# A change to a kernel

A Trainium2 kernel in raw Bass. Each change is traced through the code before it is run; then its result is given, and at the end why.

## The inputs

From the reference program:

~~~python
D_MODEL = 2048
BATCH = 1
SEQ = 256
DEPTH = 1
N_MIXERS = 4
HEAD_DIM = 128
N_HEADS = D_MODEL // HEAD_DIM
Q_BLOCK = 128
EPS = 1e-6
FOX_FGATE_BIAS = 2.0
MLA_Q_RANK = 512
MLA_KV_RANK = 512
MLA_NOPE = 128
MLA_ROPE = 64
MLA_V = 128
ROPE_THETA = 10000.0
SGU_CHUNK = 128
SGU_WIDTH = D_MODEL
SGU_GROUP_DIM = 128
SGU_GROUPS = SGU_WIDTH // SGU_GROUP_DIM
D_FF = 5632
CONV_WIDTH = 3
CHUNK = 64
HG_HEADS = 8
HG_DK = 128
HG_DV = 128
HG_WIDTH = HG_HEADS * HG_DV
AT_HEADS = 16
AT_DH = 64
AT_WIDTH = AT_HEADS * AT_DH
LEFT_CHUNKS = 8
BAND = (LEFT_CHUNKS + 1) * CHUNK
REL_CLIP = 256
N_REL = 2 * REL_CLIP + 1
D_FF_2 = 4 * D_MODEL
N_BRANCH = 2
D_IN = 4 * HG_WIDTH + 3 * AT_WIDTH + N_BRANCH * D_MODEL
SPLIT_POINTS = (HG_WIDTH, 2 * HG_WIDTH, 3 * HG_WIDTH, 4 * HG_WIDTH,
                4 * HG_WIDTH + AT_WIDTH, 4 * HG_WIDTH + 2 * AT_WIDTH, 4 * HG_WIDTH + 3 * AT_WIDTH)
_drawn_inputs = setup_inputs
def setup_inputs(seed=0):
    out = dict(first_inputs(seed))
    for name, value in second_inputs(seed + 1).items():
        if name != "x":
            out[name + "_2"] = value
    return out
def setup_inputs(seed=0):
    import zlib
    import numpy as np
    out = dict(_drawn_inputs(seed))
    spreads = {}
    factors = {'ffn_conv_b': 7.111,
     'hg_norm_w_2': 25.502,
     'rel_bias_2': 24.554,
     'norm_mix_w_2': 6.469,
     'norm_mlp_w_2': 16.437,
     'norm_final_w_2': 7.393}
    for name, (base, spread) in spreads.items():
        noise = np.random.default_rng([zlib.crc32(name.encode()), seed]).standard_normal(out[name].shape)
        drawn = base * np.exp(spread * noise) if base else spread * noise
        out[name] = __import__('jax').numpy.asarray(drawn.astype(out[name].dtype))
    for name, factor in factors.items():
        out[name] = (out[name] * factor).astype(out[name].dtype)
    return out
~~~

## The kernel

This version passes the check below. Parts that the changes do not touch are left out, as marked.

~~~python
from contextlib import ExitStack
import numpy as np
import concourse.bass as bass
from concourse import mybir
ALU = mybir.AluOpType
ACT = mybir.ActivationFunctionType
AX_X, AX_XY = mybir.AxisListType.X, mybir.AxisListType.XY
F32 = mybir.dt.float32
F32R = mybir.dt.float32r
U8 = mybir.dt.uint8
P = 128
T = 256
TT = T // P
D = 2048
KT = D // P
# ... lines 16 to 18 left out
JT = CW // P
RING = 4
AHEAD = RING - 1
SLOT_K = 2
# ... lines 23 to 25 left out
GROUPS = FOX_H // JT
# ... lines 27 to 33 left out
REL = 256
# ... lines 35 to 37 left out
C_ID, C_CAUSAL, C_BAND, C_END = 0, 128, 384, 640
# ... lines 39 to 68 left out
def build_program(nc, a, out):
    with ExitStack() as ctx:
        def sb(name, shape, dt=F32):
            return ctx.enter_context(nc.sbuf_tensor(name, shape, dt))
        def sem(name):
            return ctx.enter_context(nc.semaphore(name))
# ... lines 75 to 78 left out
        B_hi, B_lo = sb("B_hi", [P, KT, T], F32R), sb("B_lo", [P, KT, T], F32R)
# ... lines 80 to 83 left out
        gain = sb("gain", [P, G_END])
        conv = sb("conv", [P, 4, 2 * D_FF // P])
        hg_gain = sb("hg_gain", [P, P])
        pT = sb("pT", [P, 2, 3 * P])
# ... lines 88 to 90 left out
        ident = const[:, C_ID:C_ID + P]
# ... lines 92 to 111 left out
        acc = ctx.enter_context(nc.psum_tensor("acc", [P, 8, CW], F32))
        BK = [(0, 1), (2, 3), (4, 5), (6, 7)]
        D1_BANKS, D1_TURN, D1_LAST = [BK[2], BK[3], BK[2], BK[3]], [BK[0], BK[3], BK[1], BK[0]], [BK[3], BK[0], BK[1], BK[3]]
        D2_BANKS, D2_LAST = [BK[1], BK[2], BK[3], BK[1]], [BK[0], BK[2], BK[3], BK[1]]
# ... lines 116 to 121 stand in the diff
        ident_in, const_in, tab_in, f_kept = sem("ident_in"), sem("const_in"), sem("tab_in"), sem("f_kept")
        x_early, w_early, mix_in, mix_turned = sem("x_early"), sem("w_early"), sem("mix_in"), sem("mix_turned")
# ... lines 124 to 134 left out
        turned, turn_act, turn_dve = sem("turned"), sem("turn_act"), sem("turn_dve")
        squares, sums, rstd_ready = sem("squares"), sem("sums"), sem("rstd_ready")
        z1_out, res1_out, up1_out, down1_out = sem("z1_out"), sem("res1_out"), sem("up1_out"), sem("down1_out")
# ... lines 138 to 152 left out
        probs_turned, probs_kept, mixed = sem("probs_turned"), sem("probs_kept"), sem("mixed")
        mixed_hi, mixed_lo = sem("mixed_hi"), sem("mixed_lo")
        gate_sig, gated, last_gate = sem("gate_sig"), sem("gated"), sem("last_gate")
        filled, zeros = sem("filled"), sem("zeros")
        lv_ready, lv_done, lv_kept = sem("lv_ready"), sem("lv_done"), sem("lv_kept")
# ... lines 158 to 182 left out
        TN_X, TN_RES1, TN_VALUE, TN_DOWN1 = 0, 4, 8, 9
        TN_HG = TN_DOWN1 + 4
        TN_MERGE, TN_RES2, TN_FFN2 = TN_HG + 6, TN_HG + 10, TN_HG + 14
        def tn_hg(g, k):
            return TN_HG + (g * 2 + k if k < 2 else 4 + g)
        BY_BLOCK = [TN_RES1 + m for m in range(3)] + [TN_HG + n for n in range(6)] + [TN_MERGE + n for n in range(3)] + [TN_RES2 + n for n in range(3)]
# ... lines 189 to 198 left out
        HG_AT, HG_Q = [23, 58], [15, 55]
        AT_AT = [99, 141]
# ... lines 201 to 213 left out
        def at_steps(p):
            steps = []
# ... lines 216 to 224 left out
        def fox_steps(p, last=False):
            begun = (3, 5, 7, 9)
            after = {"mix": 4, "turn_p": 2, "score": 0, "turn_qk": -1} if last else \
                    {"mix": 5, "turn_p": 2, "score": 0, "turn_qk": -2}
            return [(kind, j) for kind in ("mix", "turn_p", "score", "turn_qk") for j in range(JT)
                    if p == begun[j] + after[kind]]
        stage_q, stage_k = unit(0), unit(1)
        v_sb, sq_sb = unit(2), unit(3)
# ... lines 233 to 257 left out
        h_q, h_k, run, rest = unit(4), unit(5), unit(6), unit(7)
# ... lines 259 to 278 left out
            return u.rearrange("p (a m q) -> p m a q", a=4, m=JT * TT)
        def as_quads(u):
# ... lines 281 to 292 stand in the diff
        def _(sp):
            x = a["x"].rearrange("b (t p) d -> p (b t) d", p=P)
            def load(R, p, w, row, col, wait=True):
# ... lines 296 to 298 left out
                src = w[row:row + SLOT_K * P, bass.ds(col, CW)].rearrange("(k p) n -> p k n", p=P)
                sp.dma_start(raw[:, ring, :].rearrange("p (k n) -> p k n", k=SLOT_K), src).then_inc(landed[ring], 16)
# ... lines 301 to 377 left out
        def _(pe):
            def gemm(R, p, hi, lo, kp, banks, first, last, late=None, half=None):
                pe.wait_ge(w_lo_ready, RING * R + p + 1)
                ring = p % RING
                for t in range(TT):
                    if late and t == 1:
                        pe.wait_ge(*late)
                    for kk in range(SLOT_K):
                        kt = kp * SLOT_K + kk
# ... lines 387 to 394 left out
            def turn(src, n):
                pe.wait_ge(turn_act, n)
                pe.wait_ge(turn_dve, n)
# ... lines 398 to 403 stand in the diff
            def chunk_of_resid(c):
                return lambda t, j: resid[:, t, c * CW + j * P:c * CW + (j + 1) * P]
            def turn_pair(j0, done):
                for j in (j0, j0 + 1):
                    for t in range(TT):
                        m = pe.transpose(acc[:, 4 + j, t * P:(t + 1) * P], chunk_of_resid(0)(t, j), ident)
# ... lines 410 to 416 left out
            def wait_high(kt):
                c, j = divmod(kt, JT)
                pe.wait_ge(*((turn_act, c + 1) if j == JT - 1 else (early_hi, (JT - 1) * c + j + 1)))
            def wait_low(kt):
                c, j = divmod(kt, JT)
                pe.wait_ge(*((turn_dve, c + 1) if j == JT - 1 else (early_lo, (JT - 1) * c + j + 1)))
            def early_products(x, w, p, kk, start=False):
                kt = p * SLOT_K + kk
# ... lines 425 to 493 left out
            def cumulate():
# ... lines 495 to 497 left out
                pe.matmul(acc[0:FOX_H, 7, P:T], logf[:, 1, :], until[:, 0:P], start=False, stop=True).then_inc(cum_turned, 1)
# ... lines 499 to 519 left out
            def fox_step(kind, g, j):
                n = JT * g + j
                if kind == "score":
                    pe.wait_ge(qk_kept, n + 1)
                    scores(n, qT, kT)
                if kind == "turn_p":
# ... lines 526 to 536 stand in the diff
                        first_steps(p)
                    else:
                        for kind, j in fox_steps(p):
                            fox_step(kind, g - 1, j)
# ... lines 541 to 558 left out
            for p, (c, k) in enumerate(OUT1):
# ... lines 560 to 568 left out
                if p == 0:
                    pe.wait_ge(mixed_lo, FOX_H - JT)
                if p in (12, 14):
                    pe.wait_ge(mixed_lo, FOX_H - (14 - p))
                gemm(R2, p, B_hi, B_lo, k, BK[c % 2], k == 0, k == SPC - 1, late)
            def ups1(R, i, first=False):
                for p in range(2 * SPC):
                    c, s = divmod(p, SPC)
                    if first:
                        if p == 0:
# ... lines 579 to 585 stand in the diff
                        pe.wait_ge(up1_out, 2 * i - 1 + p // SPC)
                    gemm(R, p, A_hi, A_lo, s, BK[c], s == 0, s == SPC - 1)
            def downs(R, p0, banks, free, ready, steps=None, operand=(C_hi, C_lo)):
# ... lines 589 to 603 left out
            def last_value(q):
                if q == 2:
                    pe.wait_ge(up1_out, 2 * FFN1)
                    turn(halves(up_q), TN_VALUE)
            def down1_steps(q):
                if q == 1:
                    pe.wait_ge(gated, FFN1 + 1)
# ... lines 611 to 617 stand in the diff
            downs(R4 - 2, 0, D1_LAST, [(down1_out, 4 * FFN1 - 6), (down1_out, 4 * FFN1 - 4), (down1_out, 4 * FFN1 - 5), (down1_out, 4 * FFN1 - 3)], (gated, FFN1),
                  down1_steps, (B_hi, B_lo))
            def level(g, k):
                n = (LEVELS + 1) * g + k
                o = turn_ps if k % 2 == 0 else pair3
                pe.wait_ge(lv_ready, n + 1)
                if k >= 2:
                    pe.wait_ge(lv_kept, n - 1)
                elif k == 0:
                    pe.wait_ge(turn_dve, tn_hg(g, 1) + 1)
# ... lines 628 to 663 left out
            def at_step(kind, g, j):
                n = FOX_H + 8 * g + j
                pair = FOX_H + 4 * g + j // 2
                if kind == "score":
                    pe.wait_ge(qk_kept, pair + 1)
                    if j % 2 == 0:
                        pair_scores(n)
                if kind == "turn_p":
                    turn_probs(n, j % 2)
                if kind == "mix" and j % 2 == 1:
                    pe.wait_ge(probs_kept, n + 1)
                    pe.wait_ge(z2_out, 8 + 6 * g + 3)
                    pe.wait_ge(mixed_lo, pair)
                    heads = [(slice(u * AT_D, (u + 1) * AT_D), (j - 1 + u) * AT_D) for u in range(2)]
                    for c, (v_at, first, last) in enumerate([(0, True, True), (0, True, False), (CW, False, True)]):
                        t = slice(min(c, 1) * P, min(c, 1) * P + P)
                        for u, (r, d) in enumerate(heads):
                            m = pe.matmul(acc[r, 5, t], v2[:, v_at + d:v_at + d + AT_D], pT[:, u, c * P:(c + 1) * P],
                                          start=first, stop=last)
                    m.then_inc(mixed, 2)
            for p in range(Z2 * SPC):
# ... lines 685 to 691 stand in the diff
                    if kind == "level":
                        level(g, k)
                    if kind == "mix":
# ... lines 695 to 699 left out
                if p in (0, 2, 4, 6):
                    pe.wait_ge(turn_dve, TN_DOWN1 + p // 2 + 1)
# ... lines 702 to 705 left out
            for p in range(NCH * SPC):
                n, s = divmod(p, SPC)
                if p == 0:
                    pe.wait_ge(z2_out, Z2 - 1)
                    pe.wait_ge(turn_dve, TN_HG + 6)
                if p == H:
                    pe.wait_ge(z2_out, Z2)
                    pe.wait_ge(mixed_lo, FOX_H + AT_H // 2)
                if s % H == 0 and n:
                    pe.wait_ge(merge_read, 2 * n - 1 + s // H)
                gemm(R5, p, B_hi, B_lo, s, BK[s // H], s % H == 0, s % H == H - 1)
            for p in range(NCH * SPC):
# ... lines 718 to 724 stand in the diff
                    if n < 2:
                        pe.wait_ge(merge_read, 2 * NCH - 1 + n)
# ... lines 727 to 729 left out
            def ups2(R, i, first=False):
                for p in range(SPC):
                    if first:
                        if p == 0:
# ... lines 734 to 740 stand in the diff
                        pe.wait_ge(up2_out, i)
                    gemm(R, p, B_hi, B_lo, p, BK[3 if first else 0], p == 0, p == SPC - 1)
# ... lines 743 to 753 left out
            def last_downs():
# ... lines 755 to 759 left out
                def tile_products(t, q, out, part=slice(0, CW // 2)):
                    ts = slice(t * P, (t + 1) * P)
                    for kk in range(SLOT_K):
                        wh, wl = (in_turn(w[:, q % RING, kk * CW:(kk + 1) * CW])[:, part, :] for w in (w_hi, w_lo))
                        kt, last = q % 2 * SLOT_K + kk, q % 2 == 1 and kk == SLOT_K - 1
# ... lines 765 to 780 left out
        def _(act):
            chain = Chain(act, act_self)
            def split(R, p):
# ... lines 784 to 787 left out
                act.activation(w_hi[:, q % RING, :], raw[:, q % RING, :], ACT.Copy).then_inc(w_hi_ready, 1)
            def evacuate(dst, banks, scale, after, done, func=ACT.Copy, half=None, first=None, blocks=False):
                for t in range(TT):
# ... lines 791 to 796 left out
                    else:
                        m = act.activation(halved(dst[:, t * CW:(t + 1) * CW]), in_order(acc[:, banks[t], :]), func,
                                           scale=scale[:, t:t + 1])
# ... lines 800 to 802 left out
            def evacuate_blocks(dst, t, bank, scale, func=ACT.Copy):
                for h in range(2):
                    src = in_order(acc[:, bank, :])[:, h, :].rearrange("p (j b q) -> p j b q", j=JT // 2, b=4)
                    m = act.activation(by_block(dst, t)[:, h * JT // 2:(h + 1) * JT // 2], src, func, scale=scale[:, t:t + 1])
                return m
            def square(k, c):
                act.wait_ge(squares, NCH * k + c)
                for t in range(TT):
                    m = act.activation(junk[:, :], resid[:, t, c * CW:(c + 1) * CW], ACT.Square, scale=D ** -0.5,
                                       accum_out=ssq[:, t * NCH + c:t * NCH + c + 1])
                    if t < TT - 1:
                        chain.link(m)
                m.then_inc(squares, 1)
# ... lines 816 to 826 stand in the diff
                act.wait_ge(half_back, 64 * (nth + 1))
                if g is not None:
                    for j in range(JT):
                        v = src.rearrange("p (a j e) -> p j a e", a=4, j=JT)[:, j]
                        m = act.activation(v, v, ACT.Copy, scale=gain[:, g + kt + j:g + kt + j + 1])
                    chain.link(m)
                act.activation(in_tokens(hi[:, kt:kt + JT, :]), from_quads(src), ACT.Copy).then_inc(turn_act, 1)
            def softmax(n, buf):
                act.wait_ge(masked, n + 1)
                for t in range(TT):
                    v = prob[:, buf, t * P:t * P + (t + 1) * P]
                    m = act.activation(v, v, ACT.Exp, scale=-1.0, bias=least[:, 2 * buf + t:2 * buf + t + 1],
                                       accum_out=psums[:, 2 * buf + t:2 * buf + t + 1])
                m.then_inc(exped, 1)
            def keep_probs(n, u=0):
# ... lines 842 to 850 stand in the diff
            def early_operand(j):
                return act.activation(A_hi[:, j, :], acc[:, 4 + j, 0:T], ACT.Copy,
                                      scale=gain[:, G_MIX + j:G_MIX + j + 1])
            def x_operand(c):
                act.wait_ge(turned, c + 1)
                for j in range(JT):
                    kt = c * JT + j
                    act.activation(A_hi[:, kt, :], turn_ps[:, j * T:(j + 1) * T], ACT.Copy,
                                   scale=gain[:, G_MIX + kt:G_MIX + kt + 1]).then_inc(
# ... lines 860 to 870 left out
            act.wait_ge(turned, 1)
            early_operand(2).then_inc(early_hi, 1)
            early_operand(3).then_inc(turn_act, 1)
# ... lines 874 to 877 left out
            def keep_tabs():
# ... lines 879 to 882 left out
                act.activation(fq_scale, gain[:, G_FQ:G_FQ + 1], ACT.Copy, scale=-float(P) ** -0.5).then_inc(tabs_kept, 1)
            def first_steps(p):
# ... lines 885 to 894 left out
                if p == 6:
                    act.wait_ge(f_in, 32)
                    act.activation(fw_hi, fw_raw.rearrange("p (k n) -> p k n", k=KT), ACT.Copy).then_inc(f_hi, 1)
# ... lines 898 to 904 left out
                if p == 9:
                    act.wait_ge(f_turned, 1)
                    act.activation(f_lin, acc[0:2 * FOX_H, 6, 0:T], ACT.Copy).then_inc(f_kept, 1)
# ... lines 908 to 931 left out
            def fox_step(kind, g, j):
                n = JT * g + j
                if kind == "turn_qk":
                    act.wait_ge(qk_back, 128 * (g + 1))
                    act.wait_ge(scored, n)
                    act.activation(tokens(qT), of_quads(fox_q, j), ACT.Copy, scale=fq_scale)
                    act.activation(tokens(kT), of_quads(fox_k, j), ACT.Copy,
                                   scale=gain[:, G_FK:G_FK + 1]).then_inc(qk_kept, 1)
                if kind == "score":
                    softmax(n, j % 2)
# ... lines 942 to 948 stand in the diff
                    if first:
                        first_steps(p)
                    else:
                        if isinstance(g, int) and p in (0, 2, 4):
                            spread_gates(1 + p // 2)
                        for kind, j in fox_steps(p):
                            fox_step(kind, g - 1, j)
                    c, s = divmod(p, SPC)
                    if s == SPC - 1:
                        if not first:
                            act.wait_ge(*((mixed, JT * g) if c == 2 else (qk_block, 2 * g - 1 + c)))
                        evacuate((stage_q, stage_k, v_sb)[c], BK[c % 2], rstd, RING * R + p + 1, z1_out,
# ... lines 961 to 976 left out
            def flatten(n, first=False):
# ... lines 978 to 980 left out
                act.activation(up_f.rearrange("p (m a q) -> p m a q", m=JT * TT, a=4), from_quads(up_t),
                               ACT.Copy).then_inc(up1_flat, 1)
            def conv_tap(i, half, src, dst, done):
                for j in range(JT):
                    col = JT * i + j + half * (D_FF // P)
                    m = act.activation(dst[:, j * T:(j + 1) * T], src[:, j * T:(j + 1) * T], ACT.Identity,
                                       scale=conv[:, 2, bass.ds(col, 1)], bias=conv[:, 3, bass.ds(col, 1)])
# ... lines 988 to 1071 left out
            def keep_z2(c):
                after = RING * R4 + SPC * (c + 1)
                banks = BK[c % 2]
                if c < 8:
                    g, k = divmod(c, 4)
                    if k < 2 and g:
                        act.wait_ge(half_block, BY_BLOCK.index(tn_hg(0, k)) + 1)
# ... lines 1079 to 1083 left out
                    if k == 3:
                        act.wait_ge(turn_dve, tn_hg(g, 1) + 1)
                        act.wait_ge(z2_out, c + 1)
                        act.activation(unit(14), h_g, ACT.Sigmoid).then_inc(hg_sig, 1)
                elif 8 <= c < 11 or 14 <= c < 17:
# ... lines 1089 to 1091 left out
                    if k < 2:
                        act.wait_ge(*((qk_block, 2 * GROUPS + 1 + k) if g else (half_block, BY_BLOCK.index(tn_hg(1, 1)) + 1)))
                        evacuate((stage_q, stage_k)[k], banks, rstd, after, z2_out, blocks=True)
                    else:
                        act.wait_ge(*((mixed, FOX_H + 8) if g else (turn_dve, tn_hg(1, 1) + 1)))
                        evacuate(v2, banks, rstd, after, z2_out)
                else:
                    if c == 11:
                        act.wait_ge(hg_normed, 2)
                    if c == 12:
                        act.wait_ge(half_sent, 16 * (BY_BLOCK.index(tn_hg(1, 2)) + 1))
                    if c == 13:
                        act.wait_ge(turn_dve, TN_HG + 6)
# ... lines 1105 to 1109 left out
            def at_step(kind, g, j):
                n = FOX_H + 8 * g + j
                pair = FOX_H + 4 * g + j // 2
                if kind == "turn_qk":
                    act.wait_ge(qk_back, 128 * (GROUPS + g + 1))
                    act.wait_ge(scored, n)
                    act.wait_ge(lv_done, 2 * (LEVELS + 1))
                    act.activation(tokens(q2T), of_quads(at_q, j // 2), ACT.Copy, scale=-float(AT_D) ** -0.5)
                    act.activation(tokens(k2T), of_quads(at_k, j // 2), ACT.Copy).then_inc(qk_kept, 1)
                if kind == "score":
                    softmax(n, j % 2)
                if kind == "turn_p":
                    keep_probs(n, j % 2)
# ... lines 1123 to 1128 stand in the diff
                    square(2, 3)
                    act.wait_ge(rstd_ready, 3)
                if p == AT_AT[0] - 3:
                    act.activation(small[:, 128:129], eps[:, 0:1], ACT.Exp)
                step = hg_step(p)
                if step:
                    g, kind, k = step
                    if kind in ("turn_q", "turn_f"):
                        f = kind == "turn_f"
                        act.wait_ge(half_back, 64 * (BY_BLOCK.index(tn_hg(g, f)) + 1))
                        act.wait_ge(turn_dve, tn_hg(g, f))
# ... lines 1140 to 1142 left out
                        act.activation(as_quads(unit(14)), from_quads(hg_t), ACT.Sigmoid).then_inc(turn_act, 1)
                    if kind == "mix":
                        act.wait_ge(hg_mixed, g + 1)
                        act.wait_ge(hg_gated, g + 1)
                        act.activation(unit(14), pair3, ACT.Square, scale=P ** -0.5).then_inc(hg_square, 1)
# ... lines 1148 to 1154 stand in the diff
                split(R5, p)
                n, s = divmod(p, SPC)
                if n in (2, 3) and s == 1:
                    operand_back(TN_MERGE + n - 2, block_t, A_hi, (n - 2) * JT)
# ... lines 1159 to 1176 left out
            def up2_operand(i, hi):
                act.wait_ge(up2_back, 64 * (i + 1))
                act.activation(in_tokens(hi[:, 0:JT, :]), from_quads(block_t), ACT.Copy).then_inc(up2_hi, 1)
# ... lines 1180 to 1231 left out
            def inverse_root_seed(t):
                act.wait_ge(sums, 4 + t + 1)
                act.activation(half_root[:, t:t + 1], ssum[:, t:t + 1], ACT.Sqrt, scale=0.25).then_inc(last_root, 1)
# ... lines 1235 to 1240 left out
            def scale_tile(t):
                act.wait_ge(last_rstd, t + 1)
                act.wait_ge(gained, 2)
                for c in range(2):
                    v = resid[:, t, c * CW:(c + 1) * CW]
                    act.activation(v, v, ACT.Copy, scale=rstd[:, t:t + 1]).then_inc(scaled_act, 1)
# ... lines 1247 to 1259 left out
        def _(dve):
            chain = Chain(dve, dve_self)
            f32 = lambda ap: ap.bitcast(F32)
            def split(R, p):
                q = p + AHEAD
                dve.wait_ge(w_hi_ready, RING * R + q + 1)
                dve.tensor_tensor(w_lo[:, q % RING, :], raw[:, q % RING, :], f32(w_hi[:, q % RING, :]),
                                  ALU.subtract).then_inc(w_lo_ready, 1)
# ... lines 1268 to 1280 stand in the diff
                dve.tensor_tensor(in_tokens(lo[:, kt:kt + JT, :]), from_quads(src), f32(in_tokens(hi[:, kt:kt + JT, :])),
                                  ALU.subtract).then_inc(turn_dve, 1)
            def half_blocks(n, x, src, ready):
                nth = BY_BLOCK.index(n)
                dve.wait_ge(*ready)
                if nth:
                    dve.wait_ge(half_sent, 16 * nth)
# ... lines 1288 to 1290 left out
            def chunk_of_resid(c):
                return lambda t: resid[:, t, c * CW:(c + 1) * CW]
            def flat(v):
                return v.rearrange("p k t -> p (k t)")
# ... lines 1295 to 1307 left out
            def mask_only(n, buf, added, bank=6):
                dve.wait_ge(scored, n + 1)
                dve.memset(wait_slot, 0.0)
                for t in range(TT):
                    v = slice(t * P, t * P + (t + 1) * P)
                    m = dve.tensor_tensor_reduce(
                        out=prob[:, buf, v], in0=acc[:, bank, v], in1=added(t),
                        scale=1.0, scalar=3e38, op0=ALU.add, op1=ALU.min,
                        accum_out=least[:, 2 * buf + t:2 * buf + t + 1])
                m.then_inc(masked, 1)
            def normalise(n, buf):
                dve.wait_ge(exped, n + 1)
                chain.link(dve.reciprocal(precip[:, 2 * buf:2 * buf + 2], psums[:, 2 * buf:2 * buf + 2]))
                for t in range(TT):
# ... lines 1322 to 1330 stand in the diff
                    out=A_lo[:, j, :], in0=acc[:, 4 + j, 0:T], scalar=gain[:, G_MIX + j:G_MIX + j + 1],
                    in1=f32(A_hi[:, j, :]), op0=ALU.mult, op1=ALU.subtract)
            def early_split(kk):
                v = slice(kk * CW, (kk + 1) * CW)
                dve.wait_ge((w0_hi, w_hi_ready)[kk], 1)
                return dve.tensor_tensor(w_lo[:, 0, v], raw[:, 0, v], f32(w_hi[:, 0, v]), ALU.subtract)
            def x_operand(c):
                for j in range(JT):
                    kt = c * JT + j
                    if j % 2 == 0:
                        dve.wait_ge(*((turn_act, c + 1) if j else (early_hi, (JT - 1) * c + 2)))
                    dve.scalar_tensor_tensor(
                        out=A_lo[:, kt, :], in0=turn_ps[:, j * T:(j + 1) * T], scalar=gain[:, G_MIX + kt:G_MIX + kt + 1],
                        in1=f32(A_hi[:, kt, :]), op0=ALU.mult, op1=ALU.subtract).then_inc(
# ... lines 1345 to 1351 left out
            early_operand(3).then_inc(turn_dve, 1)
# ... lines 1353 to 1355 left out
            def first_steps(p):
# ... lines 1357 to 1360 left out
                if p == 6:
                    dve.wait_ge(f_hi, 1)
                    dve.tensor_tensor(fw_lo, fw_raw.rearrange("p (k n) -> p k n", k=KT), f32(fw_hi),
                                      ALU.subtract).then_inc(f_lo, 1)
                lb0, lb1 = gain[:, G_LB:G_LB + HG_H], gain[:, G_LB + HG_H:G_LB + 2 * HG_H]
                if p == 7:
# ... lines 1367 to 1369 left out
                    dve.tensor_tensor(lb_tmp[:, 8:16], lb1, lb_tmp[:, 16:24], ALU.subtract).then_inc(lb_shift, 1)
# ... lines 1371 to 1389 left out
                if p == 13:
                    dve.wait_ge(f_log, 1)
                    dve.scalar_tensor_tensor(out=logf, in0=f_logit.rearrange("p (t h) -> p t h", t=TT), scalar=0.0,
                                             in1=f_abs.rearrange("p (t h) -> p t h", t=TT),
                                             op0=ALU.min, op1=ALU.subtract).then_inc(log_f, 1)
                if p == 2 * SPC:
                    dve.wait_ge(const_in, 16)
                    dve.wait_ge(cum_turned, 1)
                    dve.tensor_copy(cum, acc[0:FOX_H, 7, 0:T]).then_inc(cum_kept, 1)
            def blocked_heads(u):
                return u.rearrange("p (b m q) -> p b m q", b=4, m=2 * JT)
            def head_squares(u, nth):
                dve.wait_ge(z1_out, nth)
# ... lines 1403 to 1406 left out
            def head_norm(u, nth):
                dve.wait_ge(head_rstd, nth)
# ... lines 1409 to 1413 left out
            def mask_gates(g):
                dve.wait_ge(gate_in[g], 16)
                v = gates[:, g * JT:(g + 1) * JT, 0:3:2, :]
                mask = const[:, C_CAUSAL + P:C_CAUSAL + 2 * P].unsqueeze(1).unsqueeze(1).to_broadcast([P, JT, 2, P])
                chain.link(dve.tensor_tensor(v, v, mask, ALU.add))
            def fox_step(kind, g, j):
                n = JT * g + j
# ... lines 1421 to 1427 stand in the diff
                    if first:
                        first_steps(p)
                    else:
                        if p == 0 and g == 1:
                            dve.wait_ge(levels_made, 1)
                            mask_gates(0)
                        if p in (10, 14, 18) and g == 1:
                            mask_gates(p // 4 - 1)
                        for kind, j in fox_steps(p):
                            fox_step(kind, g - 1, j)
                    if p == SPC + 3:
                        head_squares(stage_q, 3 * g + 1)
                    if p == SPC + 5:
                        head_norm(stage_q, 2 * g + 1)
# ... lines 1442 to 1444 left out
                        qk_blocks(fox_x, stage_q, 2 * g + 1)
# ... lines 1446 to 1567 left out
            def half_low(half):
                dve.wait_ge(gated_hi, FFN1 + half)
                k = slice(2 * half, 2 * half + 2)
                dve.tensor_tensor(flat(B_lo[:, k, :]), u_T[:, half * CW:(half + 1) * CW], f32(flat(B_hi[:, k, :])),
                                  ALU.subtract).then_inc(gated, 1)
# ... lines 1573 to 1589 left out
            def make_level(g, k):
# ... lines 1591 to 1596 left out
                dve.tensor_tensor(z[:, :, 1, :], q[:, :, 1, :], r[:, :, 1, :], ALU.mult).then_inc(lv_ready, 1)
# ... lines 1598 to 1616 left out
            for p in range(Z2 * SPC):
# ... lines 1618 to 1621 left out
                if p == 2:
                    operand(TN_DOWN1 + 3, A_hi, A_lo, 3 * JT, G_MIX2)
                    sum_squares(2)
# ... lines 1625 to 1630 stand in the diff
                    if kind == "turn_q":
                        dve.wait_ge(turn_act, tn_hg(g, 0) + 1)
                        if g:
                            dve.wait_ge(lv_done, LEVELS + 1)
# ... lines 1635 to 1641 stand in the diff
                            v = slice(j * T, (j + 1) * T)
                            m = dve.tensor_scalar(run[:, v], unit(14)[:, v], one_lb[:, h:h + 1], lbnd[:, h:h + 1],
                                                  ALU.mult, ALU.add)
                        chain.link(m)
                        scale = float(P) ** -0.5
                        dve.tensor_scalar(h_k, run, -scale, scale, ALU.mult, ALU.add).then_inc(turn_dve, 1)
                        dve.wait_ge(lv_ready, (LEVELS + 1) * g + 1)
                        dve.wait_ge(turn_dve, tn_hg(g, 1) + 1)
# ... lines 1650 to 1657 left out
                for g, b in enumerate(HG_AT):
# ... lines 1659 to 1668 left out
                    for k in range(2):
                        if p == SPC * (4 * g + k + 1) + 1:
                            u = (stage_q, stage_k)[k]
                            half_blocks(tn_hg(g, k), hg_x, lambda t: u[:, t * CW:(t + 1) * CW], (z2_out, 4 * g + k + 1))
                    if p == 4 * SPC * (g + 1):
                        dve.wait_ge(hg_sig, g + 1)
                        chain.link(dve.tensor_tensor(h_g, h_g, unit(14), ALU.mult))
# ... lines 1676 to 1682 stand in the diff
                        m = dve.tensor_tensor(biased, mask, rel_rows[:, :, ::-1], ALU.subtract)
                        m.then_inc(bias_made, 1)
                        dve.wait_ge(bias_made, g + 1)
                for g, c in enumerate((8, 14)):
                    for k in range(2):
                        if p == SPC * (c + k + 1) + 1:
                            nth = 2 * (GROUPS + g) + k
# ... lines 1690 to 1698 left out
            for p in range(NCH * SPC):
# ... lines 1700 to 1705 left out
                if s % H == H - 1:
# ... lines 1707 to 1709 left out
                    if k == 0 and n:
                        dve.wait_ge(half_block, BY_BLOCK.index(TN_MERGE + n - 1) + 1)
# ... lines 1712 to 1715 left out
                    if k == 1:
                        dve.wait_ge(merge_read, 2 * n + 2)
                        dve.tensor_tensor(stage_q, stage_q, stage_k, ALU.add).then_inc(merged_out, 1)
# ... lines 1719 to 1815 left out
        def _(pool):
# ... lines 1817 to 1858 left out
            def half_send(n, x):
                nth = BY_BLOCK.index(n)
# ... lines 1861 to 1867 left out
            def half_bring(n, dst, free):
                nth = BY_BLOCK.index(n)
# ... lines 1870 to 1894 left out
            def load_bias(g):
                rel = a["rel"]
                src = bass.AP(tensor=rel.tensor, offset=rel[8 * g:8 * g + 1, REL - P + 1:REL - P + 2].offset,
# ... lines 1898 to 1975 left out
~~~

## The check

Each version is built for the chip and then run in the instruction-level simulator with its race detector on. The run must end, and the outputs must be finite and agree with the reference within bounds. A version can fail by a data race, a semaphore race, a deadlock, NaN or inf, wrong values, a read of memory that it has not written, or a refusal by the build. The simulator fills memory that was never written with NaN and refuses most reads of bytes that still belong to an earlier tile.

## Change 1, to the kernel above

~~~diff
--- before.py
+++ after.py
@@ -116,6 +116,7 @@
         LAST_BANK = (D2_LAST[3][1], D2_LAST[0][0])
         turn_ps = acc[:, 4:6, :].rearrange("p b c -> p (b c)")
         pair3 = acc[:, 6:8, :].rearrange("p b c -> p (b c)")
+        turn_halves = acc[:, 4:6, :].rearrange("p h (m q) -> p m h q", q=P // 2)
         landed = [sem(f"landed{i}") for i in range(RING)]
         w_hi_ready, w_lo_ready, slot_done = sem("w_hi_ready"), sem("w_lo_ready"), sem("slot_done")
         x_in = [sem(f"x_in{c}") for c in range(NCH)]
@@ -281,12 +282,16 @@
             return u.rearrange("p (m a q) -> p m a q", m=JT * TT, a=4)
         def in_tokens(v):
             return v.rearrange("p k (t a q) -> p (k t) a q", t=TT, a=4)
+        def row_halves(v):
+            return v.rearrange("p k (t h q) -> p (k t) h q", t=TT, h=2)
         def in_turn(w):
             return w.rearrange("p (h n) -> p n h", h=2)
         def columns(o):
             return o.rearrange("p (n h) -> p n h", h=2)
         def in_order(o):
             return o.rearrange("p (n h) -> p h n", h=2)
+        def mix_out(j):
+            return acc[:, 5, j % 2 * T:j % 2 * T + T]
         def halved(v):
             return v.rearrange("p (h n) -> p h n", h=2)
         @block.sync
@@ -398,6 +403,15 @@
                 for j in range(JT):
                     for t in range(TT):
                         m = pe.transpose(turn_ps[:, j * T + t * P:j * T + (t + 1) * P], src(t, j), ident)
+                m.then_inc(turned, 1)
+            def turn_in_halves(src, n):
+                pe.wait_ge(turn_act, n)
+                pe.wait_ge(turn_dve, n)
+                for j in range(JT):
+                    for t in range(TT):
+                        for h in range(2):
+                            r = slice(h * P // 2, (h + 1) * P // 2)
+                            m = pe.transpose(turn_halves[:, j * TT + t, h, :], src(t, j)[r, :], ident[r, r])
                 m.then_inc(turned, 1)
             def halves(u):
                 return lambda t, j: u[:, t * CW + j * P:t * CW + (j + 1) * P]
@@ -526,11 +540,11 @@
                     turn_probs(n, j % 2)
                 if kind == "mix":
                     pe.wait_ge(probs_kept, n + 1)
-                    pe.wait_ge(mixed_lo, n)
+                    pe.wait_ge(mixed_lo, n - 1 if j > 1 else n)
                     pe.wait_ge(z1_out, 3 * g + 3)
-                    v = halves(v_sb)
-                    pe.matmul(acc[:, 5, 0:T], v(0, j), pT[:, 0, 0:T], start=True, stop=False)
-                    pe.matmul(acc[:, 5, P:T], v(1, j), pT[:, 0, T:T + P], start=False, stop=True).then_inc(mixed, 1)
+                    v, o = halves(v_sb), mix_out(j)
+                    pe.matmul(o, v(0, j), pT[:, 0, 0:T], start=True, stop=False)
+                    pe.matmul(o[:, P:T], v(1, j), pT[:, 0, T:T + P], start=False, stop=True).then_inc(mixed, 1)
             def fox_pass(R, g, first=False):
                 for p in range(3 * SPC):
                     if first:
@@ -579,7 +593,7 @@
                             pe.wait_ge(res1_out, 3)
                         if p == 2:
                             pe.wait_ge(res1_out, 4)
-                            turn(chunk_of_resid(3), TN_RES1)
+                            turn_in_halves(chunk_of_resid(3), TN_RES1)
                         if p in (0, 2, 4, 6):
                             pe.wait_ge(turn_dve, TN_RES1 + p // 2 + 1)
                     elif p % SPC == 0:
@@ -611,7 +625,7 @@
                 if q >= 3 and q % 2 == 1:
                     m = (q - 3) // 2
                     pe.wait_ge(down1_out, 4 * (FFN1 - 1) + m + 1)
-                    turn(chunk_of_resid(m), TN_DOWN1 + m)
+                    turn_in_halves(chunk_of_resid(m), TN_DOWN1 + m)
             with pe.Fori(1, FFN1 - 1) as i:
                 pass1(R3 + U1 + B3 * (i - 1), i)
             pass1(R4 - 2 - B3, FFN1 - 1, D1_TURN, last_value)
@@ -685,7 +699,7 @@
                 c, s = divmod(p, SPC)
                 if p == 2:
                     pe.wait_ge(down1_out, 4 * FFN1)
-                    turn(chunk_of_resid(3), TN_DOWN1 + 3)
+                    turn_in_halves(chunk_of_resid(3), TN_DOWN1 + 3)
                 step = hg_step(p)
                 if step:
                     g, kind, k = step
@@ -718,7 +732,7 @@
                 n, s = divmod(p, SPC)
                 if p == 3:
                     pe.wait_ge(merged_out, NCH)
-                    turn(halves(stage_q), TN_MERGE)
+                    turn_in_halves(halves(stage_q), TN_MERGE)
                 if p in (0, 2, 4, 6):
                     pe.wait_ge(turn_dve, TN_MERGE + p // 2 + 1)
                 if s == 0:
@@ -734,7 +748,7 @@
                             pe.wait_ge(res2_out, 3)
                         if p == 2:
                             pe.wait_ge(res2_out, 4)
-                            turn(chunk_of_resid(3), TN_RES2)
+                            turn_in_halves(chunk_of_resid(3), TN_RES2)
                         if p in (0, 2, 4, 6):
                             pe.wait_ge(turn_dve, TN_RES2 + p // 2 + 1)
                     elif p == 0 and not isinstance(i, int):
@@ -816,11 +830,11 @@
             def operand(n, hi, kt, g=None):
                 act.wait_ge(turned, on_pe(n + 1))
                 if g is None:
-                    m = act.activation(hi[:, kt:kt + JT, :].rearrange("p k t -> p (k t)"), turn_ps, ACT.Copy)
+                    m = act.activation(row_halves(hi[:, kt:kt + JT, :]), turn_halves, ACT.Copy)
                 else:
                     for j in range(JT):
-                        m = act.activation(hi[:, kt + j, :], turn_ps[:, j * T:(j + 1) * T], ACT.Copy,
-                                           scale=gain[:, g + kt + j:g + kt + j + 1])
+                        m = act.activation(row_halves(hi[:, kt + j:kt + j + 1, :]), turn_halves[:, TT * j:TT * (j + 1)],
+                                           ACT.Copy, scale=gain[:, g + kt + j:g + kt + j + 1])
                 m.then_inc(turn_act, 1)
             def operand_back(n, src, hi, kt, g=None):
                 nth = BY_BLOCK.index(n)
@@ -842,9 +856,9 @@
                 act.wait_ge(probs_turned, n + 1)
                 act.wait_ge(mixed, n - u)
                 act.activation(pT[:, u, :], acc[:, 7, 0:3 * P], ACT.Copy).then_inc(probs_kept, 1)
-            def keep_mix(n, nth, dst):
+            def keep_mix(n, nth, dst, j=0):
                 act.wait_ge(mixed, n + 1)
-                act.activation(dst, acc[:, 5, 0:T].unsqueeze(1), ACT.Copy).then_inc(mixed_hi, 1)
+                act.activation(dst, mix_out(j).unsqueeze(1), ACT.Copy).then_inc(mixed_hi, 1)
             act.dma_start(ident, a["const"][:, C_ID:C_ID + P]).then_inc(ident_in, 16)
             act.wait_ge(mix_turned, 1)
             chain.link(act.activation(gain[:, G_MIX:G_MIX + KT], acc[:, 3, 0:KT], ACT.Copy))
@@ -942,7 +956,7 @@
                 if kind == "turn_p":
                     keep_probs(n)
                 if kind == "mix":
-                    keep_mix(n, n, B_hi[:, bass.ds(n, 1), :])
+                    keep_mix(n, n, B_hi[:, bass.ds(n, 1), :], j)
             def fox_pass(R, g, first=False):
                 for p in range(3 * SPC):
                     split(R, p)
@@ -1123,6 +1137,8 @@
                 if kind == "mix" and j % 2 == 1:
                     keep_mix(n, pair, B_hi[:, pair - 8:pair - 7, :])
             for p in range(Z2 * SPC):
+                if p in [b - 1 for b in AT_AT]:
+                    at_step("turn_qk", AT_AT.index(p + 1), 0)
                 split(R4, p)
                 if p == 2:
                     operand(TN_DOWN1 + 3, A_hi, 3 * JT, G_MIX2)
@@ -1148,7 +1164,8 @@
                     if kind == "turn_y":
                         operand_back(tn_hg(g, 2), y_t[g], B_hi, g * JT)
                 for kind, g, j in at_steps(p):
-                    at_step(kind, g, j)
+                    if kind != "turn_qk" or j:
+                        at_step(kind, g, j)
                 if p % SPC == SPC - 1:
                     keep_z2(p // SPC)
             for p in range(NCH * SPC):
@@ -1268,13 +1285,16 @@
             def operand(n, hi, lo, kt, g=None):
                 dve.wait_ge(turn_act, n + 1)
                 if g is None:
-                    m = dve.tensor_tensor(flat(lo[:, kt:kt + JT, :]), turn_ps, f32(flat(hi[:, kt:kt + JT, :])), ALU.subtract)
+                    k = slice(kt, kt + JT)
+                    m = dve.tensor_tensor(row_halves(lo[:, k, :]), turn_halves, f32(row_halves(hi[:, k, :])), ALU.subtract)
                 else:
-                    for j in range(JT):
-                        m = dve.scalar_tensor_tensor(
-                            out=lo[:, kt + j, :], in0=turn_ps[:, j * T:(j + 1) * T],
-                            scalar=gain[:, g + kt + j:g + kt + j + 1], in1=f32(hi[:, kt + j, :]),
+                    for m in range(JT * TT):
+                        j = m // TT
+                        lo_m, hi_m = (row_halves(u[:, kt:kt + JT, :])[:, m] for u in (lo, hi))
+                        last = dve.scalar_tensor_tensor(
+                            out=lo_m, in0=turn_halves[:, m], scalar=gain[:, g + kt + j:g + kt + j + 1], in1=f32(hi_m),
                             op0=ALU.mult, op1=ALU.subtract)
+                    m = last
                 m.then_inc(turn_dve, 1)
             def operand_back(n, src, hi, lo, kt):
                 dve.wait_ge(turn_act, n + 1)
@@ -1322,9 +1342,9 @@
                     v = prob[:, buf, t * P:t * P + (t + 1) * P]
                     m = dve.tensor_scalar(v, v, precip[:, 2 * buf + t:2 * buf + t + 1], None, ALU.mult)
                 m.then_inc(probs, 1)
-            def keep_mix(nth, hi, lo):
+            def keep_mix(nth, hi, lo, j=0):
                 dve.wait_ge(mixed_hi, nth + 1)
-                dve.tensor_tensor(lo, acc[:, 5, 0:T].unsqueeze(1), f32(hi), ALU.subtract).then_inc(mixed_lo, 1)
+                dve.tensor_tensor(lo, mix_out(j).unsqueeze(1), f32(hi), ALU.subtract).then_inc(mixed_lo, 1)
             def early_operand(j):
                 dve.wait_ge(*((early_hi, j + 1) if j < 3 else (turn_act, 1)))
                 return dve.scalar_tensor_tensor(
@@ -1421,7 +1441,7 @@
                 if kind == "score":
                     mask_scores(n, j % 2, lambda t: gates[:, n, t:2 * t + 1, :].rearrange("p b c -> p (b c)"))
                 if kind == "mix":
-                    keep_mix(n, B_hi[:, bass.ds(n, 1), :], B_lo[:, bass.ds(n, 1), :])
+                    keep_mix(n, B_hi[:, bass.ds(n, 1), :], B_lo[:, bass.ds(n, 1), :], j)
             def fox_pass(R, g, first=False):
                 for p in range(3 * SPC):
                     split(R, p)
@@ -1625,6 +1645,8 @@
                     dve.wait_ge(hg_gain_in, 16)
                     dve.wait_ge(levels_made, 1)
                     dve.wait_ge(filled, 4)
+                if p in HG_AT:
+                    dve.memset(rest, 1.0).then_inc(lv_ready, 1)
                 step = hg_step(p)
                 if step:
                     g, kind, k = step
@@ -1635,7 +1657,6 @@
                         dve.tensor_tensor(as_quads(h_q), from_quads(hg_t), as_quads(unit(14)),
                                           ALU.mult).then_inc(turn_dve, 1)
                     if kind == "turn_f":
-                        dve.memset(rest, 1.0).then_inc(lv_ready, 1)
                         dve.wait_ge(turn_act, tn_hg(g, 1) + 1)
                         for j in range(JT):
                             h = g * JT + j
@@ -1676,7 +1697,7 @@
                         dve.tensor_tensor(heads_of(h_g), heads_of(h_g),
                                           hg_gain[:, :].unsqueeze(1).to_broadcast([P, 2 * JT, P]),
                                           ALU.mult).then_inc(hg_gated, 1)
-                for g, at in enumerate((AT_AT[0] - 1, AT_AT[0] + 24)):
+                for g, at in enumerate((AT_AT[0] - 3, AT_AT[0] + 24)):
                     if p == at:
                         dve.wait_ge(bias_in[g], 16)
                         mask = const[:, C_BAND:C_BAND + T].unsqueeze(1).to_broadcast([P, 8, T])
~~~

### Trace

1. Hunks, in order.
   - `turn_halves`: a view of banks 4 and 5, shape [128, 8, 2, 64], with index h as the bank.
   - `row_halves`, and `mix_out(j)`: bank 5, columns 0..255 or 256..511 by the parity of j.
   - `turn_in_halves`: 16 transposes of 64 partitions each into `turn_halves`; increments `turned`.
   - PE `fox_step` "mix": writes `mix_out(j)`; the `mixed_lo` wait becomes `n - 1 if j > 1 else n`.
   - Five calls of `turn` become `turn_in_halves` (RES1, DOWN1 twice, MERGE, RES2).
   - ACT and DVE `operand` read `turn_halves`.
   - ACT and DVE `keep_mix` take j.
   - ACT: at_step "turn_qk" for j = 0 moves to the start of p = 98 and p = 140.
   - DVE: the memset of `rest` (`lv_ready`) moves to p = 23 and p = 58; the first bias mask moves from p = 98 to p = 96.

2. `turn_halves`. Bank 4+h holds 512 columns, which is 8 groups of 64, so m = j*TT+t runs 0..7. Trip j=0, t=0: rows 0..63 go to bank 4, columns 0..63; rows 64..127 go to bank 5, columns 0..63. Last trip j=3, t=1: m=7, columns 448..511 of each bank. Each destination is [128, 64], the source is [64, 128], and `ident[r, r]` is the 64-square identity on the same partitions. Do two row tiles share a bank? The Trainium skill's PSUM page says different row tiles may not write one bank at once; rows 0..63 only touch bank 4 and rows 64..127 only bank 5. That closes.

3. Operands. `row_halves(hi[:, kt:kt+JT, :])` is [128, 8, 2, 64], since k steps 256 and t steps 128, which merge. For element (m, h, q) the token is t*128 + h*64 + q, which is the row transposed. With a gain, ACT slices `turn_halves[:, TT*j:TT*(j+1)]` as [128, 2, 2, 64] against one k. DVE takes m = 0..7 with j = m // 2 and [128, 2, 64] on every operand. DVE has one PSUM input. `m = last` restores the instruction for `then_inc`. DVE still waits `turn_act` n+1, so ACT has left both banks. Does any `turn` still feed `operand`? `TN_VALUE` keeps `turn`, and its consumer is left out; `x_operand` keeps the `turn_ps` layout on both sides.

4. Moved DVE memset. `lv_ready` still gains one per group before `dve.wait_ge(lv_ready, (LEVELS + 1) * g + 1)`, provided turn_f falls at or after 23 and 58; `hg_step` is left out. For g=1, turn_q waits `lv_done` LEVELS+1, and `HG_Q` names 55, before 58. The printed lines show no early write of `rest`.

5. Moved turn_qk. At p=98 ACT waits `qk_back`, `scored` FOX_H and `lv_done` 2*(LEVELS+1). Does it sit before something that the waited engines need? Split 98 serves slot 101, so PE can run through 100; `HG_AT` names 58 for group 1. For g=1 the blocks are made at p = 8*16+1 = 129, before 140. The bias buffers and the rest of `at_steps` are left out; no fault shows.

6. The mix. KT = 16 and SLOT_K = 2 put SPC at 8. In `fox_steps` mix falls at p = 8, 10, 12, 14, turn_p at 5, 7, 9, 11, score at 3, 5, 7, 9. For group start n=0: j=0 waits `mixed_lo` 0; j=1 waits 1; j=2 waits `mixed_lo` 1; j=3 waits 2. Mix 2 overwrites columns 0..255, last read by DVE's `keep_mix(0)`, which is what value 1 proves. So no bytes are shared with mix 1, in columns 256..511.

7. Does a bank conflict remain? Mix 1 is read by ACT `keep_mix` at its p=10 (after `mixed` 2), then by DVE at its p=10 (after `mixed_hi` 2), which raises `mixed_lo` to 2. Mix 2 on PE no longer waits for that 2. All three accesses are in bank 5 on all 128 partitions. The PSUM page states that a TensorE write against a ScalarE or VectorE read collides within one bank and quadrant, disjoint columns included.

8. Could another wait order them? Mix 2 waits `probs_kept` 3, from ACT `keep_probs(2)` at its p=9, in front of ACT's `keep_mix(1)`; that step itself waits `mixed` 2, so PE has issued mix 1 but its readers have not run. `z1_out` 3g+3 belongs to the previous pass. The gemms before PE's p=12 need `w_lo_ready` up to RING*R+12, which DVE's split gives at its p=8 (q=p+3), before DVE's p=10. `turn_probs(3)` at PE p=11 needs probabilities that DVE makes in "score" at its p=9, again before keep_mix; its own waits are left out, but the printed producers precede. Nothing printed orders mix 2 after either reader of mix 1. Mix 3 against `keep_mix(2)` fails the same way: `mixed_lo` 2 proves only `keep_mix(1)`; `keep_probs(3)` at ACT p=11 precedes `keep_mix(2)` at 12.

9. The same looseness lets ACT `keep_mix(2)`, gated by `mixed` 3 alone, read bank 5 while DVE still reads mix 1. The printed `x_operand` waits so that ACT has finished both halves of a bank before DVE starts, which shows that bank granularity is honoured elsewhere.

10. Weighing. The transposes keep row tiles in separate banks and the operand shapes agree. The loosened wait leaves PE writes to bank 5 unordered with DVE reads of bank 5, for j = 2 and j = 3 of every group, and with ACT reads in every group but the last, first met in the first group that mixes. No data value is overwritten, so the failure is expected as a bank conflict reported as a race, before any value comparison. The remaining doubt is whether an unseen wait in `turn_probs` or `scores` covers it.

Verdict before the run: it fails with a data race (chance of passing: 17 in 100).

### Result

The version failed with a data race.

~~~text
PsumBankConflict: PSUM bank conflict (core 0): PE WRITE(acc) and the earlier Activation READ(acc) both use PSUM bank 5, partitions 0-31, and nothing orders them: the earlier instruction is Activation instruction #124 and engine PE is only synchronized with Activation instructions through #122.
Prior Instruction I-9054 : ACT Activation wait:S[mixed]>=2 out=[dt.float32r@B_hi_set+256:[[4096, 128], [1, 256]]] in=[dt.float32@acc_set+2816:[[4096, 128], [1, 256]], 0, 1, 0] func=ActivationFunctionType.Copy  update:S[mixed_hi]++1
Current Instruction I-1956 :  PE Matmult wait:S[z1_out]>=3 out=[dt.float32@acc_set+2560:[[4096, 128], [1, 256]]] in=[dt.float32@pT_set:[[768, 128], [1, 256]], dt.float32@scratch_set+2304:[[15360, 128], [1, 128]]] start_tensor_calc=True stop_tensor_calc=False tile_size=(128, 128) tile_position=(0, 0) 
~~~

## Why change 1 failed

Another version passed the same check. Against the failing version (the hunks that bear on the fault; 3 others are left out):

~~~diff
--- before.py
+++ after.py
@@ -290,8 +290,6 @@
             return o.rearrange("p (n h) -> p n h", h=2)
         def in_order(o):
             return o.rearrange("p (n h) -> p h n", h=2)
-        def mix_out(j):
-            return acc[:, 5, j % 2 * T:j % 2 * T + T]
         def halved(v):
             return v.rearrange("p (h n) -> p h n", h=2)
         @block.sync
@@ -540,11 +538,11 @@
                     turn_probs(n, j % 2)
                 if kind == "mix":
                     pe.wait_ge(probs_kept, n + 1)
-                    pe.wait_ge(mixed_lo, n - 1 if j > 1 else n)
+                    pe.wait_ge(mixed_lo, n)
                     pe.wait_ge(z1_out, 3 * g + 3)
-                    v, o = halves(v_sb), mix_out(j)
-                    pe.matmul(o, v(0, j), pT[:, 0, 0:T], start=True, stop=False)
-                    pe.matmul(o[:, P:T], v(1, j), pT[:, 0, T:T + P], start=False, stop=True).then_inc(mixed, 1)
+                    v = halves(v_sb)
+                    pe.matmul(acc[:, 5, 0:T], v(0, j), pT[:, 0, 0:T], start=True, stop=False)
+                    pe.matmul(acc[:, 5, P:T], v(1, j), pT[:, 0, T:T + P], start=False, stop=True).then_inc(mixed, 1)
             def fox_pass(R, g, first=False):
                 for p in range(3 * SPC):
                     if first:
@@ -856,9 +854,9 @@
                 act.wait_ge(probs_turned, n + 1)
                 act.wait_ge(mixed, n - u)
                 act.activation(pT[:, u, :], acc[:, 7, 0:3 * P], ACT.Copy).then_inc(probs_kept, 1)
-            def keep_mix(n, nth, dst, j=0):
+            def keep_mix(n, nth, dst):
                 act.wait_ge(mixed, n + 1)
-                act.activation(dst, mix_out(j).unsqueeze(1), ACT.Copy).then_inc(mixed_hi, 1)
+                act.activation(dst, acc[:, 5, 0:T].unsqueeze(1), ACT.Copy).then_inc(mixed_hi, 1)
             act.dma_start(ident, a["const"][:, C_ID:C_ID + P]).then_inc(ident_in, 16)
             act.wait_ge(mix_turned, 1)
             chain.link(act.activation(gain[:, G_MIX:G_MIX + KT], acc[:, 3, 0:KT], ACT.Copy))
@@ -1342,9 +1345,9 @@
                     v = prob[:, buf, t * P:t * P + (t + 1) * P]
                     m = dve.tensor_scalar(v, v, precip[:, 2 * buf + t:2 * buf + t + 1], None, ALU.mult)
                 m.then_inc(probs, 1)
-            def keep_mix(nth, hi, lo, j=0):
+            def keep_mix(nth, hi, lo):
                 dve.wait_ge(mixed_hi, nth + 1)
-                dve.tensor_tensor(lo, mix_out(j).unsqueeze(1), f32(hi), ALU.subtract).then_inc(mixed_lo, 1)
+                dve.tensor_tensor(lo, acc[:, 5, 0:T].unsqueeze(1), f32(hi), ALU.subtract).then_inc(mixed_lo, 1)
             def early_operand(j):
                 dve.wait_ge(*((early_hi, j + 1) if j < 3 else (turn_act, 1)))
                 return dve.scalar_tensor_tensor(
~~~

The failing line is `pe.wait_ge(mixed_lo, n - 1 if j > 1 else n)`, together with `mix_out(j)`, which puts odd mixes in columns 256 to 511 of the same bank 5.

The message's prior read at `acc_set+2816` is 5·512 + 256: ACT `keep_mix(1)`, waiting `mixed` 2. Its current write at `acc_set+2560` is 5·512: the first matmul of mix 2. For n = 2 the loosened wait asks only `mixed_lo` 1, which proves `keep_mix(0)`. `probs_kept` 3 comes from ACT before `keep_mix(1)`, and `z1_out` 3 is older. Neither wait covers the read, and by the message PE is ordered with ACT only through #122, while the read is #124.

The columns are disjoint, but the deciding rule is per bank. The Trainium skill's PSUM page says that a TensorE write and a ScalarE read in one bank and quadrant collide at disjoint columns too, and the message applies the same rule.

The repair's `pe.wait_ge(mixed_lo, n)` makes each mix wait for DVE's `keep_mix(n - 1)`, which itself waits for ACT's through `mixed_hi`. This cures the race. Dropping `mix_out` returns to one half. The printed wait alone gives this order, whatever the 3 left-out hunks do.

A chip is exposed too: the page reports error 1004 and wrong reads when the accesses overlap in time; not run.

The trace in hindsight. Steps 6 to 8 decided it: `mixed_lo` 1 proves only `keep_mix(0)`, while ACT `keep_mix(1)` still reads bank 5. The message names exactly that pair, mix 2 against that read.

Step 8 relied on the left-out waits of `turn_probs` and on the unprinted call of `normalise`; the message's limit of #122, below #124, settles that no hidden wait covers the pair. SPC = 8 was inferred, not printed. Steps 4 and 5 leaned on left-out `hg_step` and `at_steps`; the printed hunks of the other version touch neither those moves nor the half-row transposes of steps 2 and 3, but 3 of its hunks are not shown, so its pass does not settle those steps here.

The further pairs of steps 8 and 9 (mix 3, and ACT against DVE) are not in the message; the passing version lacks them through `mixed_lo, n`.

To carry over. When a change alternates a PSUM result between two column halves and loosens the producer's wait, check whether both halves lie in one bank. If they do, the write must still be ordered after every other engine's earlier access to that bank and quadrant, not just to the bytes to be overwritten.
